# A change to a kernel

A Trainium2 kernel in Tile for eight cores. Each change is traced through the code before it is run; then its result is given, and at the end why.

## The inputs

From the reference program:

~~~python
D_MODEL = 2048
BATCH = 1
SEQ = 256
DEPTH = 2
N_HEADS = 8
N_KV_HEADS = 2
HEAD_DIM = 128
GQA_GROUP = N_HEADS // N_KV_HEADS
ATTN_WIDTH = N_HEADS * HEAD_DIM
KV_WIDTH = N_KV_HEADS * HEAD_DIM
Q_BLOCK = 128
ROPE_THETA = 10000.0
ROPE_PAIRS = HEAD_DIM // 4
N_FOURIER_GROUPS = 8
FOURIER_GROUP_CH = 128
FOURIER_WIDTH = N_FOURIER_GROUPS * FOURIER_GROUP_CH
OFF_Q = 0
OFF_K = OFF_Q + ATTN_WIDTH
OFF_V = OFF_K + KV_WIDTH
OFF_F = OFF_V + KV_WIDTH
OFF_GA = OFF_F + FOURIER_WIDTH
OFF_GF = OFF_GA + D_MODEL
IN_WIDTH = OFF_GF + D_MODEL
D_FF = 5632
CONV_W = 3
N_META = 16
GRID_W = 64
NORM_EPS = 1e-6
kernel_name = "hybrid_gqa_fourier_convffn_encoder"
_drawn_inputs = setup_float32
def setup_float32(seed: int = 0) -> dict:
    key = jax.random.key(0)
    ks = jax.random.split(key, 16)
    f32 = jnp.float32
    n = lambda k, shape, fan_in: jax.random.normal(k, shape, f32) * (fan_in ** -0.5)
    return {
        "x": jax.random.normal(ks[0], (BATCH, SEQ, D_MODEL), f32),
        "meta_tokens": jax.random.normal(ks[1], (N_META, D_MODEL), f32),
        "norm_mix": 1.0 + 0.05 * jax.random.normal(ks[2], (DEPTH, D_MODEL), f32),
        "norm_ffn": 1.0 + 0.05 * jax.random.normal(ks[3], (DEPTH, D_MODEL), f32),
        "w_in": n(ks[4], (DEPTH, D_MODEL, IN_WIDTH), D_MODEL),
        "b_gate": 0.02 * jax.random.normal(ks[5], (DEPTH, 2 * D_MODEL), f32),
        "q_norm": 1.0 + 0.05 * jax.random.normal(ks[6], (DEPTH, HEAD_DIM), f32),
        "k_norm": 1.0 + 0.05 * jax.random.normal(ks[7], (DEPTH, HEAD_DIM), f32),
        "w_attn_br": n(ks[8], (DEPTH, ATTN_WIDTH, D_MODEL), ATTN_WIDTH),
        "w_four": n(ks[9], (DEPTH, FOURIER_WIDTH, D_MODEL), FOURIER_WIDTH),
        "w_out": n(ks[10], (DEPTH, D_MODEL, D_MODEL), D_MODEL),
        "w_up": n(ks[11], (DEPTH, D_MODEL, 2 * D_FF), D_MODEL),
        "w_conv": n(ks[12], (DEPTH, CONV_W, D_FF), CONV_W),
        "b_conv": 0.02 * jax.random.normal(ks[13], (DEPTH, D_FF), f32),
        "w_down": n(ks[14], (DEPTH, D_FF, D_MODEL), D_FF),
    }
def setup_float32(seed=0):
    import zlib
    import numpy as np
    out = dict(_drawn_inputs(seed))
    spreads = {}
    factors = {'b_gate': 8.0, 'q_norm': 8.0, 'k_norm': 8.0, 'b_conv': 4.121}
    for name, (base, spread) in spreads.items():
        noise = np.random.default_rng([zlib.crc32(name.encode()), seed]).standard_normal(out[name].shape)
        drawn = base * np.exp(spread * noise) if base else spread * noise
        out[name] = __import__('jax').numpy.asarray(drawn.astype(out[name].dtype))
    for name, factor in factors.items():
        out[name] = (out[name] * factor).astype(out[name].dtype)
    return out
def setup_inputs():
    return {k: jnp.asarray(v).astype(jnp.bfloat16) for k, v in setup_float32(0).items()}
~~~

## The kernel

This version passes the check below.

~~~python
from contextlib import ExitStack
import numpy as np
import concourse.bass as bass
from concourse import mybir
from concourse.masks import make_identity
BF = mybir.dt.bfloat16
FH = mybir.dt.float16
F32 = mybir.dt.float32
AF = mybir.ActivationFunctionType
OP = mybir.AluOpType
AX = mybir.AxisListType
E = mybir.EngineType
L = 272
D = 2048
EPS = 1e-6
ALL = ("core_a", "core_b", "hbm")
KT = [(0, 128), (128, 128), (256, 16)]
NMAX = 146
RNG = [
    dict(win=[(0, 146), (146, 272)], mid=[(0, 146), (146, 272)], out=[(0, 145), (145, 272)]),
    dict(win=[(0, 145), (145, 272)], mid=[(15, 145), (145, 272)], out=[(16, 144), (144, 272)]),
]
LOADS_IN_FLIGHT = 4
def input_shard_spec():
    return {
        "w_attn_br": (None, None, ALL),
        "w_four": (None, None, ALL),
        "w_out": (None, None, ALL),
        "w_down": (None, None, ALL),
        "norm_ffn": (None, ALL),
        "w_conv": (None, None, ALL),
        "b_conv": (None, ALL),
    }
def _constants():
    rows = np.concatenate([np.zeros(16), np.repeat(np.arange(4), 64)])
    cols = np.concatenate([np.zeros(16), np.tile(np.arange(64), 4)])
    inv = 1.0 / (10000.0 ** (np.arange(32) / 32.0))
    d = np.arange(128)
    pos = np.where(d[:, None] < 64, rows[None, :], cols[None, :])
    ang = pos * inv[d % 32][:, None]
    cos, sin = np.cos(ang), np.sin(ang) * np.where(d % 64 < 32, -1.0, 1.0)[:, None]
    c = np.arange(128)
    a = 2 * np.pi * ((c[:, None] * c[None, :]) % 128) / 128
    cs = np.concatenate([np.cos(a), np.sin(a)], 1)
    t = np.arange(L)
    b = 2 * np.pi * ((t[:, None] * t[None, :]) % L) / L
    s = 1.0 / np.sqrt(128.0 * L)
    cl = np.zeros((128, 3, 2, L))
    for i, (o, n) in enumerate(KT):
        cl[:n, i, 0] = np.cos(b[o:o + n]) * s
        cl[:n, i, 1] = -np.sin(b[o:o + n]) * s
    sin = sin[np.where(d % 64 < 32, d + 32, d - 32)]
    rot = np.concatenate([cos, sin], 1).astype(np.float16)
    dft = np.concatenate([cs, cl[:, 0:2].reshape(128, -1)], 1).astype(np.float16)
    tail = cl[0:16, 2].reshape(16, -1).astype(np.float16)
    sel = np.repeat(np.eye(16), 8, 0)
    full = np.concatenate([np.eye(128), sel], 1).astype(np.float32)
    return rot, dft, tail, full
def kernel(tc, ins, outs):
    nc = tc.nc
    out = outs[0]
    sp, act, dve, pool, pe = nc.sync, nc.scalar, nc.vector, nc.gpsimd, nc.tensor
    rot_np, dft_np, tail_np, full_np = _constants()
    rot_d = nc.inline_tensor(rot_np, name="c_rot")
    dft_d = nc.inline_tensor(dft_np, name="c_dft")
    tail_d = nc.inline_tensor(tail_np, name="c_tail")
    full_d = nc.inline_tensor(full_np, name="c_full")
    pid = sp.partition_id()
    pidp = pool.partition_id()
    pide = pe.partition_id()
    with (
        tc.sbuf_pool(name="const", bufs=1) as cp,
        tc.sbuf_pool(name="wts", bufs=1) as wp,
        tc.sbuf_pool(name="acts", bufs=1) as ap,
        tc.psum_pool(name="ps", bufs=8) as pp,
        ExitStack() as stack,
        ExitStack() as order,
    ):
        order.enter_context(tc.manual_schedule(engines={E.PE, E.Activation, E.DVE, E.Pool}))
        st_pool = tc.sbuf_pool(name="start", bufs=1)
        sta = st_pool.__enter__()
        def psum(name="b"):
            return pp.tile([128, 512], F32, name=name, tag="b")
        def grid(p, k, n):
            return p[:, 0:k * n].rearrange("p (k n) -> p k n", k=k)
        blank = cp.tile([128, 128], BF, name="blank")
        dve.memset(blank[:], 0.0)
        def warm(k):
            p = psum("warm")
            for _ in range(k):
                pe.matmul(p[:, 0:128], blank[:], blank[:], start=True, stop=True)
        warm(30)
        full = cp.tile([128, 144], F32, name="full")
        rot = cp.tile([128, 2 * L], FH, name="rot")
        dft = cp.tile([128, 256 + 4 * L], FH, name="dft")
        tail = cp.tile([128, 2 * L], FH, name="tail")
        xt = sta.tile([128, 2, D], BF, name="xt")
        xm = sta.tile([16, D], BF, name="xm")
        x, meta = ins["x"], ins["meta_tokens"]
        vr0 = cp.tile([16, 128], BF, name="vr0")
        xm2 = sta.tile([128, 256], BF, name="xm2")
        act.dma_start(out=vr0[:], in_=ins["norm_mix"][0].rearrange("(k p) -> k p", p=128))
        for c in (0, 1024):
            sp.dma_start(out=xt[:, 0, c:c + 1024], in_=x[0, 0:128, c:c + 1024])
        act.dma_start(out=xm[:], in_=meta[:, :])
        sp.dma_start(out=xt[:, 1], in_=x[0, 128:256])
        act.dma_start(out=xm2[:], in_=meta[:, :].rearrange("t (c f) -> (t c) f", c=8))
        act.dma_start(out=full[:], in_=full_d[:, :])
        idb = cp.tile([128, 128], BF, name="idb")
        make_identity(nc, idb[:])
        pool.memset(tail[:], 0.0)
        W = {n: wp.tile([128, k, c], BF, name=n) for n, k, c in (
            ("q", 16, 128), ("kv", 2, 512), ("f", 16, 128), ("gf", 16, 256), ("ga", 16, 256),
            ("wf", 8, 256), ("wa", 8, 256), ("wo", 16, 256), ("G0", 16, 256), ("V0", 16, 256),
            ("GV", 16, 896), ("d", 44, 256))}
        loads, hold = [], []
        def load(dst, src, flight=LOADS_IN_FLIGHT):
            i = sp.dma_start(out=dst, in_=src)
            for dep in ([loads[-flight]] if len(loads) >= flight else []) + [hold.pop() for _ in hold[:]]:
                tc.add_manual_dep(i.ins, dep.ins.name,
                                  mybir.DependencyInfo(mybir.DependencyClass.Sync, mybir.DependencyReason.DATA),
                                  reason="loads in flight")
            loads.append(i)
        def cols(l, name, src, off, n, base=0, flight=LOADS_IN_FLIGHT):
            t = W[name]
            kk = src.shape[1] // 128
            step = 8 if n < 200 else 4 if n < 300 else 2
            if l == 1 and name in ("gf", "ga", "wf", "wa", "wo"):
                flight = 3
            for k0 in range(0, kk, step):
                load(t[:, k0:k0 + step, base:base + n],
                     src[l, k0 * 128:(k0 + step) * 128, bass.ds(off, n)].rearrange("(k p) c -> p k c", p=128), flight)
        wi, wu, wd = ins["w_in"], ins["w_up"], ins["w_down"]
        vr1 = cp.tile([18, 128], BF, name="vr1")
        vr2 = cp.tile([88, 64], BF, name="vr2")
        AC = [ap.tile([128, 6 * NMAX], BF, name=f"ac{i}") for i in range(2)]
        xo = AC[0][:, 0:512].rearrange("p (t c) -> p t c", t=2)
        xmo = AC[1][0:16, 0:256]
        def load_kv(l):
            load(W["kv"][:], wi[l, bass.ds(pid * 256, 256), 1024:1536].rearrange("(k p) c -> p k c", p=128))
        def load_qf(l):
            for k in (0, 8):
                load(W["q"][:, k:k + 8], wi[l, k * 128:k * 128 + 1024, bass.ds(pid * 128, 128)].rearrange("(k p) c -> p k c",
                                                                                                  p=128))
                if l == 1 and k == 0:
                    hold.append(ready["ac"])
            cols(l, "f", wi, pid * 128 + 1536, 128)
        def load_branches(l):
            cols(l, "gf", wi, pid * 256 + 4608, 256)
            cols(l, "ga", wi, pid * 256 + 2560, 256)
            cols(l, "wf", ins["w_four"], 0, 256)
            cols(l, "wa", ins["w_attn_br"], 0, 256)
            cols(l, "wo", ins["w_out"], 0, 256)
        def load_up(l, part):
            if part == 0:
                cols(l, "G0", wu, pid * 704, 256)
            else:
                cols(l, "GV", wu, pid * 704 + 256, 448)
                cols(l, "GV", wu, pid * 704 + 5632, 448, base=448)
                cols(l, "V0", wu, pid * 704 + 448 + 5632, 256)
        def load_down(l):
            for r in range(8):
                load(W["d"][:, 5 * r:5 * r + 5], wd[l, r * 704:r * 704 + 640].rearrange("(k p) c -> p k c", p=128))
            for i in range(2):
                load(W["d"][64 * i:64 * i + 64, 40:44], wd[l].rearrange("(i t x) c -> t x i c", t=2, x=704)[i, 640:704])
        load_kv(0)
        load_qf(0)
        sp.dma_start(out=rot[:], in_=rot_d[:, :])
        sp.dma_start(out=dft[:, 0:256], in_=dft_d[:, 0:256])
        id32 = full[:, 0:128]
        idh = cp.tile([128, 128], FH, name="idh")
        oneb = cp.tile([128, 128], BF, name="oneb")
        ones128 = cp.tile([128, 128], BF, name="ones128")
        one8 = cp.tile([8, 128], F32, name="one8")
        one32 = cp.tile([128, 128], F32, name="one32")
        epsb = cp.tile([128, 1], F32, name="epsb")
        dummy = cp.tile([128, 1], F32, name="dummy")
        ss = ap.tile([128, 4], F32, name="ss")
        pool.memset(epsb[:], EPS)
        pool.memset(oneb[:], 1.0)
        pool.memset(ones128[:], 1.0 / 128)
        pool.memset(one8[:], 1.0 / 2048)
        pool.memset(one32[:], 1.0)
        def load_vectors():
            for l in range(2):
                for g in range(2):
                    r = 4 * l + 2 * g
                    pool.dma_start(out=vr1[r:r + 2, :],
                                 in_=ins["b_gate"][l, bass.ds(pidp * 256 + 2048 * g, 256)].rearrange("(k p) -> k p", p=128))
            pool.dma_start(out=vr1[8:10, :], in_=ins["q_norm"][:, :])
            pool.dma_start(out=vr1[10:12, :], in_=ins["k_norm"][:, :])
            pool.dma_start(out=vr1[12:16, :], in_=ins["norm_ffn"][:, :].rearrange("l (k p) -> (l k) p", p=128))
            pool.dma_start(out=vr1[16:18, :], in_=ins["norm_mix"][1, bass.ds(pidp * 256, 256)].rearrange("(k p) -> k p", p=128))
        def load_own():
            pool.dma_start(out=vr2[0:66, :], in_=ins["w_conv"][:, :, :].flatten().rearrange("(r c) -> r c", c=64))
            pool.dma_start(out=vr2[66:88, :], in_=ins["b_conv"][:, :].flatten().rearrange("(r c) -> r c", c=64))
            pool.dma_start(out=xo, in_=x[0, :, bass.ds(pidp * 256, 256)].rearrange("(t p) c -> p t c", p=128))
            pool.dma_start(out=xmo, in_=meta[:, bass.ds(pidp * 256, 256)])
        cosT, sinT = rot[:, 0:L], rot[:, L:2 * L]
        cs = dft[:, 0:256]
        cl2 = dft[:, 256:].rearrange("p (t s n) -> p t s n", t=2, s=2)
        cl3 = tail[:].rearrange("p (s n) -> p s n", s=2)
        cl = lambda i, s: cl2[:, i, s] if i < 2 else cl3[:, s]
        def preload(func):
            act.activation(out=dummy[:], in_=epsb[:], func=func)
        g0 = cp.tile([128, 16], F32, name="g0")
        psv = psum("psv")
        pe.matmul(psv[:, 0:16], vr0[:], idb[0:16, 0:16], start=True, stop=True)
        dve.tensor_copy(out=g0[:], in_=psv[:, 0:16])
        dve.tensor_copy(out=idh[:], in_=idb[:])
        h0 = ap.tile([128, 16, L], FH, name="h0")
        junk = [sta.tile([128, D], BF, name=f"junk{i}") for i in range(2)]
        preload(AF.Abs_reciprocal_sqrt)
        def turn(i, kb, on_dve):
            p = psum("pt")
            for k in range(4 * kb, 4 * kb + 4):
                pe.matmul(p[:, (k % 4) * 128:(k % 4 + 1) * 128], xt[:, i, k * 128:(k + 1) * 128], idb[:], start=True,
                          stop=True)
            o = 16 + 128 * i
            if on_dve:
                dve.tensor_tensor(out=h0[:, 4 * kb:4 * kb + 4, o:o + 128], in0=grid(p, 4, 128),
                                  in1=g0[:, 4 * kb:4 * kb + 4].unsqueeze(2).to_broadcast([128, 4, 128]), op=OP.mult)
            else:
                for k in range(4):
                    act.mul(out=h0[:, 4 * kb + k, o:o + 128], in_=grid(p, 4, 128)[:, k],
                            mul=g0[:, 4 * kb + k:4 * kb + k + 1])
        for kb in range(4):
            turn(0, kb, kb % 2 == 1)
        for kb in range(2):
            turn(1, kb, kb > 0)
        p = psum("pm")
        for k in range(16):
            pe.matmul(p[:, k * 16:(k + 1) * 16], xm[:, k * 128:(k + 1) * 128], idb[:16, :16], start=True, stop=True)
        dve.tensor_tensor(out=h0[:, :, 0:16], in0=grid(p, 16, 16), in1=g0[:].unsqueeze(2).to_broadcast([128, 16, 16]),
                          op=OP.mult)
        for kb in range(2, 4):
            turn(1, kb, True)
        warm(18)
        XT = [(xt[:, 0], 128, 16, 0), (xt[:, 1], 128, 144, 1), (xm, 16, 0, 2)]
        act.activation(out=junk[1][:, 0:256], in_=xm2[:], func=AF.Square, accum_out=ss[:, 2:3])
        act.activation(out=junk[1][:, 0:1024], in_=xt[:, 0, 1024:], func=AF.Square, accum_out=ss[:, 3:4])
        rp = ap.tile([128, L], F32, name="rp")
        rpi = ap.tile([128, L], F32, name="rpi")
        cc_ = ap.tile([128, L], F32, name="cc_")
        dgs = [cp.tile([128, 128], F32, name=f"dg32{i}") for i in range(3)]
        def scale_rows():
            dve.tensor_tensor(out=ss[:, 0:1], in0=ss[:, 0:1], in1=ss[:, 3:4], op=OP.add)
            for i in (0, 2, 1):
                sel = id32 if i < 2 else full[:, 128:144]
                dve.tensor_scalar(out=dgs[i][:, 0:128 if i < 2 else 16], in0=sel, scalar1=ss[:, i:i + 1], scalar2=None,
                                  op0=OP.mult)
        sets = [[ap.tile([128, 17 * 145 if (i, j) == (2, 0) else 16 * NMAX], BF, name=f"set{i}{j}") for j in range(2)]
                for i in range(3)]
        kvr = [ap.tile([128, 16 * NMAX], BF, name="kvr"), sets[2][0]]
        late = [ap.tile([128, 2048 + 128 * i], BF, name=f"late{i}") for i in range(2)]
        ssr = [ap.tile([8, NMAX], F32, name=f"ssr{i}") for i in range(6)]
        kvt, ready = {}, {}
        def slots(t, n, dt=BF, base=0):
            v = t[:] if dt == BF else t[:].bitcast(dt)
            return v[:, base:base + 8 * n].rearrange("p (r f) -> p r f", r=8)
        def v2(t, n):
            return t[:, 0:2 * n].rearrange("p (k n) -> p k n", k=2)
        def kv_part(h, n, rhs, kvs, between=None):
            ps_ = [psum("pk0"), psum("pk1")]
            src = kvs[h][:, 0:16 * n].rearrange("p (s f) -> p s f", s=8)
            for g, p in enumerate(ps_):
                for i in range(2):
                    for j in range(2):
                        m0 = 256 * i + 128 * g
                        pe.matmul(grid(p, 2, n)[:, i], W["kv"][:, j, m0:m0 + 128], rhs(j), start=j == 0, stop=j == 1)
            for g, p in enumerate(ps_):
                if g == 0:
                    dve.tensor_copy(out=src[:, 4 * g], in_=p[:, 0:2 * n])
                else:
                    act.copy(out=src[:, 4 * g], in_=p[:, 0:2 * n])
            if between:
                between()
            for g in (0, 4):
                ready[h, g] = dve.tensor_copy(out=src[:, g + 1:g + 4],
                                              in_=src[:, g].unsqueeze(1).to_broadcast([128, 3, 2 * n]))
            return lambda ex: ex.send(slots(kvr[h], 2 * n, FH), src, "R p S f -> S p R f", "rearrange")
        def own_kv(h, between=None):
            a, b = RNG[0]["win"][h]
            return kv_part(h, b - a, lambda j: h0[:, bass.ds(pide * 2 + j, 1), a:b],
                           [W["d"][:, 10 * i:10 * i + 10].rearrange("p k c -> p (k c)").bitcast(FH) for i in range(2)], between)
        kv0 = [own_kv(0)]
        first_rows = dve.scalar_tensor_tensor(out=junk[0][:, 0:1024], in0=xt[:, 0, 0:1024], scalar=1.0, in1=xt[:, 0, 0:1024],
                                              op0=OP.mult, op1=OP.mult, accum_out=ss[:, 0:1])
        def rows_0():
            act.activation(out=junk[1][:], in_=xt[:, 1], func=AF.Square, accum_out=ss[:, 1:2])
            scale_rows()
        kv0.append(own_kv(1, rows_0))
        def first_scale():
            p = psum("prp")
            for s, n, o, i in XT:
                pe.matmul(p[:, o:o + n], one32[:], dgs[i][:, 0:n], start=True, stop=True)
            act.activation(out=cc_[:], in_=p[:, 0:L], func=AF.Abs_reciprocal_sqrt, scale=1.0 / D, bias=epsb[:])
            return p
        def first_divisor(p):
            dve.tensor_scalar(out=rpi[:], in0=p[:, 0:L], scalar1=1.0 / D, scalar2=EPS, op0=OP.mult, op1=OP.add)
        def vectors():
            psv2 = psum("psv2")
            pe.matmul(psv2[:, 0:18], vr1[:], idb[0:18, 0:18], start=True, stop=True)
            dve.tensor_copy(out=vec[:], in_=psv2[:, 0:18])
            dve.tensor_scalar(out=vec[:, 0:8], in0=vec[:, 0:8], scalar1=0.5, scalar2=None, op0=OP.mult)
            dve.tensor_scalar(out=vec[:, 8:10], in0=vec[:, 8:10], scalar1=float(128 ** -0.5), scalar2=None, op0=OP.mult)
        vec = cp.tile([128, 18], F32, name="vec")
        cw = cp.tile([128, 8, 6], F32, name="cw")
        def small_late():
            psc = psum("psc")
            idg = idb[0:88, 0:88].rearrange("p (g b) -> p g b", b=11)
            pe.matmul(grid(psc, 8, 6)[0:64], vr2[:], idg[:, :, 0:11:2], start=True, stop=True)
            pe.matmul(grid(psc, 8, 6)[64:128, :, 0:5], vr2[:], idg[:, :, 1:11:2], start=True, stop=True)
            dve.tensor_copy(out=cw[0:64], in_=grid(psc, 8, 6)[0:64])
            dve.tensor_copy(out=cw[64:128, :, 0:5], in_=grid(psc, 8, 6)[64:128, :, 0:5])
            for j in range(2):
                p = psum("pr")
                for n, o, i in ((128, 16, 0), (128, 144, 1), (16, 0, 2)):
                    src_ = xmo[:, j * 128:(j + 1) * 128] if n == 16 else xo[:, i, j * 128:(j + 1) * 128]
                    pe.matmul(p[:, o:o + n], src_, idb[:n, :n], start=True, stop=True)
                act.copy(out=hs[:, j], in_=p[:, 0:L])
        hs = ap.tile([128, 2, L], F32, name="hs")
        gr = ap.tile([128, 2, L], F32, name="gr")
        st_pool.__exit__(None, None, None)
        lp = stack.enter_context(tc.sbuf_pool(name="late", bufs=1, reuse_waits="tile"))
        AG = "R p f -> S p R f"
        groups = [list(range(8))]
        def f32t(name):
            return lp.tile([128, 2 * NMAX], F32, name=name, tag="f", bufs=8)
        def b16t(name, dt=BF):
            return lp.tile([128, 2 * NMAX], dt, name=name, tag="h", bufs=5)
        def bc2(t, a, b):
            return t[:, a:b].unsqueeze(1).to_broadcast([128, 2, b - a])
        hv = h0[:].rearrange("p k n -> p (k n)")
        U = [hv[:, i * 548:(i + 1) * 548].rearrange("p (k n) -> p k n", k=2) for i in range(3)]
        vb = hv[:, 1644:3276].bitcast(BF).rearrange("p (k n) -> p k n", k=6)
        ZB = [hv[:, 3276 + 292 * i:3276 + 292 * (i + 1)].bitcast(BF) for i in range(3)]
        qk = lp.tile([128, 2, 384], FH, name="qk")
        vf = lp.tile([128, 2, 384], BF, name="vf")
        A = lp.tile([128, 3, 256], BF, name="A")
        V = lp.tile([128, 3, 128], BF, name="V")
        es_ = [lp.tile([128, 3, NMAX], FH, name=f"e{i}") for i in range(2)]
        def clear():
            pool.memset(qk[:, :, L:384], 0.0)
            pool.memset(vf[:, :, L:384], 0.0)
            for i in range(2):
                pool.memset(es_[i][:, 2], 0.0)
        rope = lp.tile([128, 2, 2, L], FH, name="rope")
        hs16 = gr[:, 0].bitcast(FH).rearrange("p (k n) -> p k n", k=2)
        class Exchange:
            def __init__(self, cc):
                self.cc, self.n = cc, 0
            def sem(self):
                self.n += 1
                return self.cc.sems[self.n - 1]
            def send(self, dst, src, pattern=AG, kind="repeat", sem=None):
                s = sem or self.sem()
                self.cc.remote_dma_broadcast_einops(dst, src, remote_sem=s, **{kind: pattern})
                return s, dst
            def wait(self, token, *more):
                self.cc.wait_inc(token[0], 16 * (1 + len(more)), acquire=[token[1]] + [t[1] for t in more])
        def gains(gcol, rng):
            a, b = rng
            for j in range(2):
                pool.tensor_scalar(out=gr[:, j, a:b], in0=rp[:, a:b], scalar1=vec[:, gcol + j:gcol + j + 1], scalar2=None,
                                   op0=OP.mult)
        def norm_send(ex, rng, buf, on_pool=False):
            a, b = rng
            n = b - a
            pay = b16t("pay", FH)
            sq = b16t("sq")
            dst = [slots(buf, n, FH, base=8 * n * j) for j in range(2)]
            sent = []
            def piece(j):
                dve.tensor_tensor(out=v2(pay, n)[:, j], in0=hs[:, j, a:b], in1=gr[:, j, a:b], op=OP.mult)
                sent.append(ex.send(dst[j], v2(pay, n)[:, j]))
                if on_pool:
                    pool.tensor_tensor(out=v2(sq, n)[:, j], in0=hs[:, j, a:b], in1=hs[:, j, a:b], op=OP.mult)
                else:
                    act.activation(out=v2(sq, n)[:, j], in_=hs[:, j, a:b], func=AF.Square)
            def stats(sbuf):
                p = psum("pss")
                for j in range(2):
                    pe.matmul(p[:, 0:n], oneb[:], v2(sq, n)[:, j], start=j == 0, stop=j == 1)
                st = lp.tile([1, NMAX], F32, name="st", tag="st", bufs=2)
                dve.tensor_copy(out=st[:, 0:n], in_=p[0:1, 0:n])
                t = ex.send(sbuf[:, 0:n], st[:, 0:n], "R p f -> S (R p) f")
                return dst, sbuf, sent, t
            stats.piece = piece
            stats.kv = lambda h: kv_part(h, n, lambda j: v2(pay, n)[:, j],
                                         [hv[:, 1644:], late[0][:].bitcast(FH)])(ex)
            return stats
        def norm_recv(ex, rng, token):
            a, b = rng
            n = b - a
            ex.wait(token[3])
            p = psum("pss2")
            pe.matmul(p[:, 0:n], one8[:], token[1][:, 0:n], start=True, stop=True)
            done = act.activation(out=rp[:, a:b], in_=p[:, 0:n], func=AF.Abs_reciprocal_sqrt, bias=epsb[:])
            dve.tensor_tensor(out=cc_[:, a:b], in0=rp[:, a:b], in1=rpi[:, a:b], op=OP.mult)
            dve.scalar_tensor_tensor(out=rpi[:, a:b], in0=p[:, 0:n], scalar=EPS, in1=rp[:, a:b], op0=OP.add, op1=OP.mult)
            return done
        def mm16(dst, w, m0, rhs, mw=128):
            for k in range(16):
                pe.matmul(dst, w[:, k, m0:m0 + mw], rhs(k), start=k == 0, stop=k == 15)
        def half16(dst, w, m0, i, rhs):
            for R in range(8):
                pe.matmul(dst, w[:, 2 * R + i, m0:m0 + 128], rhs(R), start=(i, R) == (0, 0), stop=(i, R) == (1, 7))
        def layer(l, ex, hin, arrive):
            win, mid, outr = RNG[l]["win"], RNG[l]["mid"], RNG[l]["out"]
            def rotary():
                for i in range(2):
                    gq = vec[:, 8 + 2 * i + l:9 + 2 * i + l]
                    dve.tensor_scalar(out=rope[:, 0, i], in0=cosT, scalar1=gq, scalar2=None, op0=OP.mult)
                for i in range(2):
                    dve.tensor_scalar(out=rope[:, 1, i], in0=sinT, scalar1=vec[:, 8 + 2 * i + l:9 + 2 * i + l], scalar2=None,
                                       op0=OP.mult)
            qf, kf = qk[:, 0], qk[:, 1]
            th, gp_ = {}, {}
            def gate_mm(name, h, j):
                a, b = mid[h]
                n = b - a
                if j == 0:
                    gp_[name, h] = psum("pg")
                mm16(grid(gp_[name, h], 2, n)[:, j], W[name], j * 128, lambda k: hin(h, k, a - win[h][0], n))
            def gate_out(name, h):
                a, b = mid[h]
                n = b - a
                t = f32t("tg")
                dve.tensor_tensor(out=v2(t, n), in0=grid(gp_[name, h], 2, n), in1=bc2(cc_, a, b), op=OP.mult)
                o = lp.tile([128, 2 * NMAX], FH, name="th", tag="th", bufs=4)
                for jj in range(2):
                    col = 4 * l + (2 if name == "gf" else 0) + jj
                    act.activation(out=v2(o, n)[:, jj], in_=v2(t, n)[:, jj], func=AF.Tanh, scale=0.5, bias=vec[:, col:col + 1])
                th[name, h] = o
            def gate(name, h, j):
                gate_mm(name, h, j)
                if j == 1:
                    late_out.append((name, h))
            late_out = []
            def flush():
                while late_out:
                    gate_out(*late_out.pop(0))
            wp_ = {}
            def project(h, name):
                a, b = win[h]
                n = b - a
                pair = "qk" if name in "qk" else name
                j = pair.index(name)
                if (pair, h) not in wp_:
                    wp_[pair, h] = psum("p" + pair)
                p = grid(wp_[pair, h], 2, n)
                if name in "kv":
                    s_, t = kvt[l, h]
                    if name == "k":
                        ex.wait((s_, t))
                    for R in range(8):
                        pe.matmul(p[:, j], idh[:], t[:, R, n * (name == "v"):n * (name == "v") + n], start=R == 0,
                                  stop=R == 7)
                else:
                    mm16(p[:, j], W[name], 0, lambda k: hin(h, k, 0, n))
            def project_out(h, name):
                a, b = win[h]
                n = b - a
                pair = "qk" if name in "qk" else name
                j = pair.index(name)
                p = grid(wp_[pair, h], 2, n)
                if pair != "qk":
                    dve.tensor_tensor(out=vf[:, "vf".index(name), a:b], in0=p[:, j], in1=cc_[:, a:b], op=OP.mult)
                elif name == "k":
                    t = f32t("tqk")
                    dve.tensor_tensor(out=v2(t, n), in0=p, in1=bc2(cc_, a, b), op=OP.mult)
                    sq = b16t("sqq")
                    act.activation(out=sq[:, 0:2 * n], in_=t[:, 0:2 * n], func=AF.Square)
                    t1 = f32t("t1")
                    pool.tensor_tensor(out=v2(t1, n), in0=v2(t, n), in1=rope[:, 0, :, a:b], op=OP.mult)
                    t2 = f32t("t2")
                    for src in (0, 32, 64, 96):
                        dst, eng = src ^ 32, pool if src == 96 else dve
                        eng.tensor_tensor(out=v2(t2, n)[dst:dst + 32], in0=v2(t, n)[src:src + 32],
                                          in1=rope[src:src + 32, 1, :, a:b], op=OP.mult)
                    return t, sq, t1, t2
            def proj(h, name):
                project(h, name)
                return project_out(h, name)
            def qk_norm(h, state):
                a, b = win[h]
                n = b - a
                t, sq, t1, t2 = state
                ps = psum("pqs")
                pe.matmul(ps[:, 0:2 * n], ones128[:], sq[:, 0:2 * n], start=True, stop=True)
                rs = f32t("rsq")
                act.activation(out=rs[:, 0:2 * n], in_=ps[:, 0:2 * n], func=AF.Abs_reciprocal_sqrt, bias=epsb[:])
                dve.tensor_tensor(out=t2[:, 0:2 * n], in0=t1[:, 0:2 * n], in1=t2[:, 0:2 * n], op=OP.add)
                dve.tensor_tensor(out=qk[:, :, a:b], in0=v2(t2, n), in1=v2(rs, n), op=OP.mult)
            def channels():
                pa = [psum("pa0"), psum("pa1")]
                for i in range(3):
                    pe.matmul(pa[i // 2][:, (i % 2) * 256:(i % 2) * 256 + 256], vf[:, 1, i * 128:(i + 1) * 128], cs, start=True,
                              stop=True)
                act.copy(out=A[:, 0:2].rearrange("p t c -> p (t c)"), in_=pa[0][:, 0:512])
                dve.tensor_copy(out=A[:, 2], in_=pa[1][:, 0:256])
            def values_T():
                pv = psum("pv")
                for i in range(3):
                    pe.matmul(pv[:, i * 128:(i + 1) * 128], vf[:, 0, i * 128:(i + 1) * 128], idb[:], start=True, stop=True)
                act.copy(out=V[:].rearrange("p t c -> p (t c)"), in_=pv[:, 0:384])
            def fourier():
                pf = psum("pf")
                for i in range(3):
                    for s in range(2):
                        pe.matmul(pf[:, 0:L], A[:, i, s * 128:(s + 1) * 128], cl(i, s), start=(i == 0 and s == 0),
                                  stop=(i == 2 and s == 1))
                fr = b16t("fr")
                act.copy(out=fr[:, 0:L], in_=pf[:, 0:L])
                return ex.send(slots(sets[1][0], L), fr[:, 0:L])
            def scores(h):
                a, b = mid[h]
                qt = [(o, min(128, b - o)) for o in range(a, b, 128)]
                dg = []
                for o, m in qt:
                    p = psum("ps")
                    pe.matmul(p[:, 0:L], qf[:, o:o + 128], kf[:, 0:L], start=True, stop=True)
                    mx = lp.tile([128, 1], F32, name="mx", tag="mx", bufs=4)
                    dve.tensor_reduce(out=mx[:], in_=p[:, 0:L], axis=AX.X, op=OP.max)
                    d = lp.tile([128, 128], FH, name="dgh", tag="dgh", bufs=4)
                    dve.tensor_scalar(out=d[:, :m], in0=idh[:, :m], scalar1=mx[:], scalar2=-1.0, op0=OP.mult, op1=OP.mult)
                    dg.append(d)
                return qt, dg
            def weights_T(h, state):
                a, b = mid[h]
                n = b - a
                qt, dg = state
                p01, p2 = psum("pst"), psum("pst2")
                e = es_[h]
                for i in range(3):
                    dst = grid(p01, 2, n)[:, i] if i < 2 else p2[:, 0:n]
                    pe.matmul(dst, kf[:, i * 128:(i + 1) * 128], qf[:, a:b], start=True, stop=False)
                    for (o2, m2), d in zip(qt, dg):
                        pe.matmul(dst[:, o2 - a:o2 - a + m2], oneb[:], d[:, :m2], start=False, stop=o2 == qt[-1][0])
                act.activation(out=e[:, 0:2, 0:n], in_=grid(p01, 2, n), func=AF.Exp)
                act.activation(out=e[:16, 2, 0:n], in_=p2[:16, 0:n], func=AF.Exp)
                return e
            def values(h, e, base):
                a, b = mid[h]
                n = b - a
                po = psum("po")
                for i in range(3):
                    pe.matmul(grid(po, 2, n)[:, 1], oneb[:], e[:, i, 0:n], start=i == 0, stop=i == 2)
                for i in range(3):
                    pe.matmul(grid(po, 2, n)[:, 0], V[:, i], e[:, i, 0:n], start=i == 0, stop=i == 2)
                rc = f32t("rc")
                dve.reciprocal(out=rc[:, 0:n], in_=grid(po, 2, n)[:, 1])
                at = b16t("at")
                dve.tensor_tensor(out=at[:, 0:n], in0=grid(po, 2, n)[:, 0], in1=rc[:, 0:n], op=OP.mult)
                return ex.send(slots(sets[1][1], n, base=base), at[:, 0:n])
            busy = False
            units = lambda *gh: [(g, h, j) for g, h in gh for j in range(2)]
            def fills(k):
                for _ in range(min(k, len(fill))):
                    gate(*fill.pop(0))
                if not busy:
                    flush()
            if l == 0:
                for h in range(2):
                    kvt[0, h] = kv0[h](ex)
                hold.append(first_rows)
                load(dft[:, 256:], dft_d[:, 256:])
                sp.dma_start(out=tail[0:16, :], in_=tail_d[:, :])
                hold.append(ready[1, 4])
                load_branches(0)
                load_up(0, 0)
                load_up(0, 1)
                load_down(0)
                warm(4)
                proj(0, "q")
                proj(1, "q")
                vectors()
                rotary()
                ps_ = first_scale()
                clear()
                proj(0, "f")
                first_divisor(ps_)
                st = [proj(0, "k")]
                proj(1, "f")
                st.append(proj(1, "k"))
                load_own()
                pool.tensor_copy(out=rp[:], in_=cc_[:])
                channels()
                qk_norm(0, st[0])
                qk_norm(1, st[1])
                preload(AF.Exp)
                proj(0, "v")
                proj(1, "v")
                tf = fourier()
                pool.tensor_tensor(out=rpi[:], in0=rpi[:], in1=cc_[:], op=OP.mult)
                fill = units(("gf", 0), ("ga", 0), ("gf", 1), ("ga", 1))
                plan = (0, 1, 1, 2, 2)
            else:
                rotary()
                arrive[0](0)
                project(0, "q")
                arrive[0](1)
                arrive[1]()
                proj(0, "f")
                s0 = proj(0, "k")
                fill = units(("gf", 0), ("ga", 0), ("gf", 1), ("ga", 1))
                proj(0, "v")
                qk_norm(0, s0)
                arrive[2](0)
                project(1, "f")
                arrive[2](1)
                project_out(1, "f")
                proj(1, "q")
                s1 = proj(1, "k")
                fills(1)
                channels()
                proj(1, "v")
                qk_norm(1, s1)
                tf = fourier()
                preload(AF.Exp)
                plan = (1, 1, 1, 1, 2)
            fills(plan[0])
            busy = True
            sc = [scores(0), scores(1)]
            values_T()
            fills(plan[1])
            es = [weights_T(0, sc[0]), weights_T(1, sc[1])]
            n0 = mid[0][1] - mid[0][0]
            flush()
            ta = [values(0, es[0], 0)]
            busy = False
            fills(plan[2])
            ta.append(values(1, es[1], 8 * n0))
            fills(plan[3])
            ex.wait(tf)
            ts_ = {}
            def branch_f(h):
                a, b = mid[h]
                n = b - a
                p = psum("psb")
                for j in range(2):
                    for R in range(8):
                        pe.matmul(grid(p, 2, n)[:, j], W["wf"][:, R, j * 128:(j + 1) * 128], tf[1][:, R, a:b], start=R == 0,
                                  stop=R == 7)
                return p
            def branch_a(h, pf_):
                a, b = mid[h]
                n = b - a
                ts = f32t("ts")
                dve.scalar_tensor_tensor(out=ts[:, 0:2 * n], in0=th["gf", h][:, 0:2 * n], scalar=1.0, in1=pf_[:, 0:2 * n],
                                         op0=OP.add, op1=OP.mult)
                ex.wait(ta[h])
                tt = f32t("tt")
                mg = b16t("mg")
                dst = [slots(sets[2][h], n, base=8 * n * j) for j in range(2)]
                sent = []
                for j in range(2):
                    p = psum("pab")
                    for R in range(8):
                        pe.matmul(p[:, 0:n], W["wa"][:, R, j * 128:(j + 1) * 128], ta[h][1][:, R, :], start=R == 0,
                                  stop=R == 7)
                    dve.scalar_tensor_tensor(out=v2(tt, n)[:, j], in0=v2(th["ga", h], n)[:, j], scalar=1.0,
                                             in1=p[:, 0:n], op0=OP.add, op1=OP.mult)
                    dve.tensor_tensor(out=v2(mg, n)[:, j], in0=v2(tt, n)[:, j], in1=v2(ts, n)[:, j], op=OP.add)
                    sent.append(ex.send(dst[j], v2(mg, n)[:, j]))
                return dst, sent
            pf0 = branch_f(0)
            tb = [branch_a(0, pf0)]
            gains(12 + 2 * l, mid[0])
            pf1 = branch_f(1)
            fills(plan[4])
            def wo(h):
                a, b = mid[h]
                n = b - a
                send = norm_send(ex, mid[h], sets[0][h], h == 1)
                ps_ = [psum("pwo0"), psum("pwo1")]
                for i in range(2):
                    ex.wait(tb[h][1][i])
                    for j in range(2):
                        half16(ps_[j][:, 0:n], W["wo"], j * 128, i, lambda R: tb[h][0][i][:, R])
                        if i == 1:
                            dve.scalar_tensor_tensor(out=hs[:, j, a:b], in0=ps_[j][:, 0:n], scalar=0.5, in1=hs[:, j, a:b],
                                                     op0=OP.mult, op1=OP.add)
                            send.piece(j)
                return send
            if l == 0:
                small_late()
            c0 = wo(0)
            fills(1)
            if l == 0:
                for i in range(3):
                    pool.memset(U[i][:, :, 0:L + 2:L + 1], 0.0)
            tcn = [c0(ssr[2 * l])]
            fills(8)
            tb.append(branch_a(1, pf1))
            preload(AF.Abs_reciprocal_sqrt)
            gains(12 + 2 * l, mid[1])
            def pays(h):
                a, b = mid[h]
                n = b - a
                return lambda k: tcn[h][0][k % 2][:, k // 2]
            def conv(h, i, pn, ys):
                oa, ob = outr[h]
                u = U[i // 2][:pn, i % 2]
                c = lambda t: cw[:pn, 3 * l + t, i:i + 1]
                y = v2(ys, ob - oa)[:pn, i % 2]
                act.activation(out=y, in_=u[:, oa + 1:ob + 1], func=AF.Identity, scale=c(1), bias=cw[:pn, 6 + l, i:i + 1])
                dve.scalar_tensor_tensor(out=y, in0=u[:, oa:ob], scalar=c(0), in1=y, op0=OP.mult, op1=OP.add)
                dve.scalar_tensor_tensor(out=y, in0=u[:, oa + 2:ob + 2], scalar=c(2), in1=y, op0=OP.mult, op1=OP.add)
            zs, acs = {}, {}
            abuf = [[sets[1][0], sets[1][1], sets[2][0]], [sets[2][1], late[0], late[1]]]
            def up_mm(h, *tiles):
                n = mid[h][1] - mid[h][0]
                p = psum("pup")
                for j, (w, c) in enumerate(tiles):
                    mm16(grid(p, len(tiles), n)[:, j], W[w], c, pays(h))
                return grid(p, len(tiles), n)
            def up_gate(h, i, between=None):
                a, b = mid[h]
                m = outr[h][1] - outr[h][0]
                if i == 0:
                    n = b - a
                    ps_ = [psum("pu0"), psum("pu1")]
                    for c in range(2):
                        ex.wait(tcn[h][2][c])
                        for j in range(2):
                            half16(ps_[j][:, 0:n], W["G0"], 128 * j, c, lambda R: tcn[h][0][c][:, R])
                    norm_recv(ex, mid[h], tcn[h])
                    preload(AF.Silu)
                else:
                    g2 = up_mm(h, ("GV", 256 * i - 256), ("GV", 256 * i - 128))
                y = f32t("y")
                z = zs[h, i] = ZB[i]
                if i < 2:
                    if i == 0:
                        for j in range(2):
                            dve.tensor_tensor(out=U[0][:, j, a + 1:b + 1], in0=ps_[j][:, 0:n], in1=cc_[:, a:b], op=OP.mult)
                    else:
                        dve.tensor_tensor(out=U[i][:, :, a + 1:b + 1], in0=g2, in1=bc2(cc_, a, b), op=OP.mult)
                    conv(h, 2 * i, 128, y)
                    conv(h, 2 * i + 1, 128, y)
                    act.activation(out=v2(z, m), in_=v2(y, m), func=AF.Silu)
                else:
                    dve.tensor_tensor(out=U[2][:, 0, a + 1:b + 1], in0=g2[:, 0], in1=cc_[:, a:b], op=OP.mult)
                    dve.tensor_tensor(out=U[2][0:64, 1, a + 1:b + 1], in0=g2[0:64, 1], in1=cc_[0:64, a:b], op=OP.mult)
                    dve.tensor_tensor(out=vb[0:64, 0, a:b], in0=g2[64:128, 1], in1=cc_[64:128, a:b], op=OP.mult)
                    for k, pn in ((4, 128), (5, 64)):
                        conv(h, k, pn, y)
                        act.activation(out=v2(z, m)[:pn, k % 2], in_=v2(y, m)[:pn, k % 2], func=AF.Silu)
            def up_val(h, t, *tiles):
                a, b = mid[h]
                n = b - a
                oa, ob = outr[h]
                m = ob - oa
                v = up_mm(h, *tiles)
                k = len(tiles)
                for lo, d0, t0 in ((0, 64, t), (64, 0, t + 1)):
                    dve.tensor_tensor(out=vb[d0:d0 + 64, t0:t0 + k, a:b], in0=v[lo:lo + 64],
                                      in1=cc_[lo:lo + 64, a:b].unsqueeze(1).to_broadcast([64, k, n]), op=OP.mult)
                ac = AC[h][:, t * m:(t + 2) * m]
                a2 = ac.rearrange("p (k n) -> p k n", k=2)
                if k == 2:
                    dve.tensor_tensor(out=a2, in0=v2(zs[h, t // 2], m), in1=vb[:, t:t + 2, oa:ob], op=OP.mult)
                else:
                    z = v2(zs[h, 2], m)
                    dve.tensor_tensor(out=a2[:, 0], in0=z[:, 0], in1=vb[:, 4, oa:ob], op=OP.mult)
                    for d0 in (0, 64):
                        ready["ac"] = dve.tensor_tensor(out=a2[d0:d0 + 64, 1], in0=z[0:64, 1], in1=vb[0:64, 5, oa:ob],
                                                        op=OP.mult)
                part = acs.setdefault(h, [])
                sem = ex.sem()
                part.append([])
                buf = abuf[h][t // 2]
                dsts = [(buf[:, 0:16 * m], ac)]
                if t == 4:
                    dsts = [(buf[:, 0:8 * m], ac[:, 0:m]), (buf[0:64, 9 * m:17 * m], ac[0:64, m:2 * m]),
                            (buf[64:128, 8 * m:16 * m], ac[64:128, m:2 * m])]
                for dst, src in dsts:
                    part[-1].append(ex.send(dst.rearrange("p (r f) -> p r f", r=8), src, sem=sem))
            def second_wo():
                c1.append(wo(1))
            def second_stats():
                tcn.append(c1[0](ssr[2 * l + 1]))
            def up(h, *between):
                up_gate(h, 0)
                for f in between[0:1]:
                    f()
                up_gate(h, 1)
                for f in between[1:2]:
                    f()
                up_gate(h, 2)
                up_val(h, 0, ("GV", 512), ("GV", 640))
                up_val(h, 2, ("GV", 768), ("V0", 0))
                up_val(h, 4, ("V0", 128))
            c1 = []
            if l == 1:
                warm(10)
            up(0, second_wo, second_stats)
            preload(AF.Abs_reciprocal_sqrt)
            def next_gains():
                if l == 1:
                    pool.tensor_copy(out=hs16, in_=hs[:])
                else:
                    for h in range(2):
                        gains(16, outr[h])
            up(1, next_gains)
            preload(AF.Abs_reciprocal_sqrt)
            def hidden(h, R, t):
                m = outr[h][1] - outr[h][0]
                if t == 5:
                    return abuf[h][2][:, (9 + 2 * R) * m:(10 + 2 * R) * m]
                return acs[h][t // 2][0][1][:, R, (t % 2) * m:(t % 2) * m + m]
            KS = [(5 * R + t, R, t) for t0 in ((0, 1), (2, 3), (4,)) for R in range(8) for t in t0]
            KS += [(40 + i, i, 5) for i in range(4)]
            def come_parts(h, i):
                if i % 16 == 0:
                    ex.wait(*acs[h][i // 16])
            if l == 0:
                tk = []
                load_kv(1)
                for h, (a, b) in enumerate(outr):
                    n = b - a
                    send = norm_send(ex, (a, b), sets[0][h])
                    for j in range(2):
                        p = psum("pd")
                        for i, (k, R, t) in enumerate(KS):
                            if j == 0:
                                come_parts(h, i)
                            pe.matmul(p[:, 0:n], W["d"][:, k, j * 128:(j + 1) * 128], hidden(h, R, t),
                                      start=i == 0, stop=i == 43)
                            if (h, j, i) == (1, 0, 15):
                                tk.append(e0(ssr[4]))
                                kvt[1, 0] = e0.kv(0)
                        dve.tensor_tensor(out=hs[:, j, a:b], in0=p[:, 0:n], in1=hs[:, j, a:b], op=OP.add)
                        send.piece(j)
                    e0 = send
                return tk, e0
            def down_t(h, c, cn, dst):
                p = psum("pdt")
                a, b = outr[h]
                for i, (k, R, t) in enumerate(KS):
                    if c == 0:
                        come_parts(h, i)
                    pe.matmul(p[:, 0:cn], hidden(h, R, t), W["d"][:, k, c:c + cn], start=i == 0, stop=i == 43)
                    if i == 0:
                        for j in range(2):
                            lo, hi = max(c, 128 * j), min(c + cn, 128 * j + 128)
                            if lo < hi:
                                pe.matmul(p[:, lo - c:hi - c], hs16[:, j, a:b], idh[:, lo - 128 * j:hi - 128 * j],
                                          start=False, stop=False)
                ot = b16t("ot")
                dve.tensor_copy(out=ot[:, 0:cn], in_=p[:, 0:cn])
                return ex.send(dst, ot[:, 0:cn])
            def store(h, *tokens):
                for t in tokens:
                    ex.wait(t)
                sp.dma_start(out=out[0, h * 128:(h + 1) * 128, :].rearrange("p (r c) -> p r c", r=8),
                             in_=slots(sets[0][h], 256))
            o0 = down_t(0, 0, 256, slots(sets[0][0], 256))
            last1 = slots(sets[0][1], 256)
            o1 = down_t(1, 0, 192, last1[:, :, 0:192])
            store(0, o0)
            o2 = down_t(1, 192, 64, last1[:, :, 192:256])
            store(1, o1, o2)
        shared = [t[:] for i in range(3) for t in sets[i]] + [t[:] for t in ssr] + [t[:] for t in late + kvr[0:1]]
        with tc.collective(replica_groups=groups, shared_outs=shared, sems=64) as cc:
            load_vectors()
            ex = Exchange(cc)
            w0 = RNG[0]["win"]
            tk, last = layer(0, ex, lambda h, k, o, n: h0[:, k, w0[h][0] + o:w0[h][0] + o + n], None)
            load_qf(1)
            load_branches(1)
            load_up(1, 0)
            load_up(1, 1)
            load_down(1)
            def hin(h, k, o, n):
                return tk[h][0][k % 2][:, k // 2, o:o + n]
            def come(h):
                def step(i):
                    if i == 0:
                        for t in tk[h][2]:
                            ex.wait(t)
                    else:
                        norm_recv(ex, RNG[1]["win"][h], tk[h])
                return step
            arrive = [come(0), lambda: (tk.append(last(ssr[5])), kvt.update({(1, 1): last.kv(1)})), come(1)]
            layer(1, ex, hin, arrive)
~~~

## The check

Each version is built for the chip and then run in the instruction-level simulator with its race detector on. The run must end, and the outputs must be finite and agree with the reference within bounds. A version can fail by a data race, a semaphore race, a deadlock, NaN or inf, wrong values, a read of memory that it has not written, or a refusal by the build. The simulator fills memory that was never written with NaN and refuses most reads of bytes that still belong to an earlier tile. Tile gives a tile its slot at its first write; tiles of one tag take their slots in the order in which the code first writes them, while other ready work may be reordered; a deadlock over slots is found when the kernel is built. The race detector takes semaphore waits and drains, with what follows from them, as order. Queue order serves between TensorE's matmuls and transposes, except in the row-tile case below; on another engine it does not order a compute instruction's write after an earlier compute instruction's read, whatever the distance. It also counts as data races, when nothing orders them, two engines on one PSUM bank and 32-partition quadrant, reads included; two matmuls from different row tiles of one tiling mode into one bank and quadrant; and two Pool instructions in which different Q7 cores both read or both write the same 16 partitions, the cores being counted from each operand's start partition. A wait on an engine's compute instruction covers its earlier compute instructions. Most reads of SBUF or PSUM bytes last written under another tensor's name are refused, padding included.

## Change 1, to the kernel above

~~~diff
--- before.py
+++ after.py
@@ -334,7 +334,8 @@
         hv = h0[:].rearrange("p k n -> p (k n)")
         U = [hv[:, i * 548:(i + 1) * 548].rearrange("p (k n) -> p k n", k=2) for i in range(3)]
         vb = hv[:, 1644:3276].bitcast(BF).rearrange("p (k n) -> p k n", k=6)
-        ZB = [hv[:, 3276 + 292 * i:3276 + 292 * (i + 1)].bitcast(BF) for i in range(3)]
+        ZB = [[hv[:, 3276 + 292 * i:3276 + 292 * (i + 1)].bitcast(BF) for i in range(3)],
+              [lp.tile([128, 2 * NMAX], BF, name=f"z{i}") for i in range(3)]]
         qk = lp.tile([128, 2, 384], FH, name="qk")
         vf = lp.tile([128, 2, 384], BF, name="vf")
         A = lp.tile([128, 3, 256], BF, name="A")
@@ -731,7 +732,7 @@
                 else:
                     g2 = up_mm(h, ("GV", 256 * i - 256), ("GV", 256 * i - 128))
                 y = f32t("y")
-                z = zs[h, i] = ZB[i]
+                z = zs[h, i] = ZB[h][i]
                 if i < 2:
                     if i == 0:
                         for j in range(2):
@@ -782,13 +783,7 @@
                 c1.append(wo(1))
             def second_stats():
                 tcn.append(c1[0](ssr[2 * l + 1]))
-            def up(h, *between):
-                up_gate(h, 0)
-                for f in between[0:1]:
-                    f()
-                up_gate(h, 1)
-                for f in between[1:2]:
-                    f()
+            def values_of(h):
                 up_gate(h, 2)
                 up_val(h, 0, ("GV", 512), ("GV", 640))
                 up_val(h, 2, ("GV", 768), ("V0", 0))
@@ -796,15 +791,22 @@
             c1 = []
             if l == 1:
                 warm(10)
-            up(0, second_wo, second_stats)
+            up_gate(0, 0)
+            second_wo()
+            up_gate(0, 1)
+            second_stats()
             preload(AF.Abs_reciprocal_sqrt)
+            up_gate(1, 0)
+            up_gate(1, 1)
+            values_of(0)
             def next_gains():
                 if l == 1:
                     pool.tensor_copy(out=hs16, in_=hs[:])
                 else:
                     for h in range(2):
                         gains(16, outr[h])
-            up(1, next_gains)
+            next_gains()
+            values_of(1)
             preload(AF.Abs_reciprocal_sqrt)
             def hidden(h, R, t):
                 m = outr[h][1] - outr[h][0]
~~~

### Trace

1. The diff, hunk by hunk.
 - `ZB` becomes two lists. `ZB[0]` keeps the three views of `h0`; `ZB[1]` holds three new tiles `z0`, `z1`, `z2`, each `[128, 2 * NMAX]` BF in pool `lp` with its own tag and one slot.
 - `up_gate` takes `z = zs[h, i] = ZB[h][i]`.
 - `up` goes. Its tail (gate 2 and the three value steps) becomes `values_of(h)`.
 - New order: gate(0,0), `second_wo`, gate(0,1), `second_stats`, preload, gate(1,0), gate(1,1), `values_of(0)`, `next_gains`, `values_of(1)`, preload.

2. Do the new `lp` tiles fit? One tile is 292 × 2 = 584 bytes per partition, so the growth is 1752 bytes. The pools are large, so the bytes are added.
 - `const`: blank 256, full 576, rot 1088, dft (256 + 1088) × 2 = 2688, tail 1088, vr0 256, idb 256, vr1 256, vr2 128, idh 256, oneb 256, ones128 256, one8 512, one32 512, epsb 4, dummy 4, g0 64, three dg32 1536, vec 72, cw 192. Sum 10256.
 - `wts`: q 4096, kv 2048, f 4096, gf 8192, ga 8192, wf 4096, wa 4096, wo 8192, G0 8192, V0 8192, GV 16 × 896 × 2 = 28672, d 44 × 256 × 2 = 22528. Sum 110592.
 - `acts`: two ac 3504, ss 16, h0 8704, rp, rpi and cc_ 3264, five sets of 4672 = 23360, set20 17 × 145 × 2 = 4930, kvr 4672, late 4096 + 4352 = 8448, six ssr 3504, hs 2176, gr 2176. Sum 64754.
 - The three together: 185602.

3. The pool on top. `start` (xt 8192, xm 4096, xm2 512, two junk 8192: 20992) is closed by `st_pool.__exit__` before `lp` opens, so only the larger of the two counts.
 - `lp` before the change: tag f 8 × 1168 = 9344, tag h 5 × 584 = 2920, qk 1536, vf 1536, A 1536, V 768, two e 1752, rope 2176, th 4 × 584 = 2336, st 2 × 584 = 1168, mx 16, dgh 1024. Sum 26112.
 - Total before: 185602 + 26112 = 211714.
 - Total after: 211714 + 1752 = 213466.

4. What is the limit? The Trainium skill's SBUF page gives 224 KiB active per partition on trn2, less 16 KiB for the DMA-descriptor scratch, leaving about 208 KiB = 212992 bytes. The scratch serves software-generated descriptors, and this kernel uses them (`pool.dma_start` in `load_vectors` and `load_own`). The old total leaves 1278 bytes, which agrees with a passing build. The new total exceeds the limit by 474 bytes. Rounding each tile up can only add to that: one8 and the ssr tiles already count on all partitions although they have eight.

5. Can any of these bytes be shared? `z0` to `z2` have distinct names, so distinct tags and no shared slot. `const`, `wts` and `acts` stay open to the end of the kernel, and `lp` is entered on `stack`, so it is open through both layers. The aliases (`xo`, `xmo`, `U`, `vb`, `hs16`, the second `kvr`) were counted once. The overrun stands.

6. The remaining places, for an ordering fault. U first: does gate(1,0) overwrite what half 0 still reads? In layer 0, half 0 writes `U` columns 1..146 and half 1 writes 147..272. Conv for half 0 reads columns 0..146, for half 1 columns 145..273. In layer 1 the writes are 16..145 and 146..272, and half 0 reads 16..145. `U[2]` for half 0 is now written after gates (1,0) and (1,1), which touch `U[0]` and `U[1]` only. Closed by the disjoint columns.

7. `cc_` after gate(1,0): `norm_recv` rewrites `cc_[:, a:b]` for 146..272 (layer 1: 145..272). `values_of(0)` reads up to 146 (145) only. `vb` for half 1 reads column `oa` = 145 in layer 0, which `values_of(0)` has written before `values_of(1)`. Closed.

8. z lifetimes: `zs[0, 0]` and `zs[0, 1]` must now survive gates (1,0) and (1,1). Those write `ZB[1]`, so half 0 is not overwritten. Each z part read in `up_val` is written by a Silu first; for chunk 5 only 64 partitions are written and only `z[0:64, 1]` is read. Legal operands in SBUF.

9. Remote buffers: does an earlier send reach a peer still reading? `abuf[1][0]` is `sets[2][1]`, read in `wo(1)`. A peer sends there in `values_of(1)`, after its `norm_recv` for half 1 took statistics that every core sends after its own `wo(1)`. `abuf[0]` is written later than before relative to `branch_a(1)`. Token waits remain inside `up_gate`: `ex.wait(tcn[h][2][c])` precedes the half-1 matmuls, and `second_stats` has filled `tcn[1]` by then.

10. `next_gains` now follows gate(1,1). It reads `rp` for both halves, written by both `norm_recv` calls, and writes `gr`, whose last reader `send.piece` ran in `wo(1)`. In layer 1 `hs16` is written there and read only in `down_t`. Closed. Tag f rotates through eight slots, and each y dies at its Silu, so no cycle over slots is seen.

11. Weighing: the reordering holds at every place tried; the riskiest access, half 0's z across half 1's gates, is closed by the separate tiles. Those same tiles bring the partition to 213466 bytes against 212992, which does not depend on schedule and is met while the kernel is built. The forecast is a refusal for lack of space, the doubt being the exact usable size.

Verdict before the run: the build refuses it (chance of passing: 11 in 100).

### Result

The version was refused by the build.

~~~text
ValueError: Not enough space for pool "late" with 27.8125 kb per partition, max_allocated=0 in MemoryType.SB. There was 26.3125 kb per partition left
Pool allocated at kernel.py:389
~~~

## Trying a fix

Steps 2 to 4 found it: `z0`, `z1` and `z2` overfill the partition, so pool "late" needs 27.8125 kb where 26.3125 kb is left. Half 1's z parts need existing bytes; `A` is dead after `fourier()` and offers three 256-element parts for at most 2 * 128 elements.

~~~diff
--- before.py
+++ after.py
@@ -335,9 +335,9 @@
         U = [hv[:, i * 548:(i + 1) * 548].rearrange("p (k n) -> p k n", k=2) for i in range(3)]
         vb = hv[:, 1644:3276].bitcast(BF).rearrange("p (k n) -> p k n", k=6)
-        ZB = [[hv[:, 3276 + 292 * i:3276 + 292 * (i + 1)].bitcast(BF) for i in range(3)],
-              [lp.tile([128, 2 * NMAX], BF, name=f"z{i}") for i in range(3)]]
         qk = lp.tile([128, 2, 384], FH, name="qk")
         vf = lp.tile([128, 2, 384], BF, name="vf")
         A = lp.tile([128, 3, 256], BF, name="A")
+        ZB = [[hv[:, 3276 + 292 * i:3276 + 292 * (i + 1)].bitcast(BF) for i in range(3)],
+              [A[:, i] for i in range(3)]]
         V = lp.tile([128, 3, 128], BF, name="V")
         es_ = [lp.tile([128, 3, NMAX], FH, name=f"e{i}") for i in range(2)]
~~~

The pool returns to its passing size. Half 1 uses 254 elements per part in layer 0 and 256 in layer 1, so each fits its row of `A`. Layer 1's `channels()` rewrites all of `A` before `fourier()` reads it, and Tile orders those writes after the z reads. The new risk is a fault in the reordered gates that the refusal hid; the disjoint `U` and `cc_` columns, unchanged Pool order and buffer waits weigh against one. Chance of passing: 89 in 100.

The patched version passed the check.

The run confirms that `late` fits again and that the reordered gates pass with half 1's z in `A`; it was not run on a chip. The patch cures the fault. It adds dependences between `A`'s uses and half 1's z, whose cost was not timed, keeps the change's new order, and gives up only the separate tiles. `qk[:, j, 0:256]` would also have room for a part, since `qk` is dead after `weights_T`.

## Why change 1 failed

The deciding rule is the capacity in the message, taken with slots rounded up. One z tile is 584 bytes, or 608 at a 32-byte step, so the three cost 1824. With that step the other `lp` tiles sum to 26656 bytes, and 28480 with the new ones, exactly what the message asks for. It leaves 26944, so the overrun is 1536.

Before the change, half 1 reused the views in `h0`, and the pool fitted with 288 bytes to spare. The 32-byte step is inferred from the exact match; the Trainium skill's SBUF page, with its 208 KiB, sets the scale.

On a chip. The build refuses this version, so no program exists and nothing reaches a chip.

The trace in hindsight. The forecast was right. Steps 2 to 5 decided it, by the real cause, but two margins in step 4 are false. "The old total leaves 1278 bytes": the message's figures give 26944 − 26656 = 288. "exceeds the limit by 474 bytes": the overrun was 28480 − 26944 = 1536. Step 4 named rounding without applying it, so the growth of 1752 bytes in step 2, the total before of 211714 in step 3 and the total of 213466 in steps 3 and 11 are too low.

Rounding the three earlier pools to 32 bytes gives 185888, leaving 27104 of 212992; the remaining 160 bytes are not explained by the printed tiles. The message settles how much was left for `late`, not the exact usable total. The patched version, with the same new order, supports the order arguments of steps 6 to 10 in the simulator.

To carry over. When a change adds tiles under new names to a nearly full partition, sum the open pools with each slot rounded up (32 bytes fits this message exactly), since a margin of a few hundred bytes can vanish. A tile already dead by then and large enough, such as `A` here, can hold the data at no cost in space.
